# Two-layer conditioned backbone: convolution, windowed attention, gated linear recurrence, MLPs

A Trainium2 kernel in Tile, and a series of changes to it. Each change is traced through the code, then its result is given.

The kernel keeps 640 tokens of 1,024 channels in `x` and runs a convolution-plus-attention layer, an MLP, a recurrent layer and a second MLP. `product` takes both operands split into an F32R high part and a remainder and sums three of the four cross terms in PSUM, in two-bank `P2` tiles. In the attention layer `scores`, `softmax` and `emit_values` work on five pairs of blocks through sixteen `S_all` slots, and `emit_values` overwrites the queries in `qh` and `ql` with the attention output, while `filler` steps generators for the modulation matrices and one convolution between them. `layer_norm` turns the convolution results into the pairs of `cm`, and `out_proj` adds both halves into `x`. Tile derives every semaphore from the code's accesses, and a tile takes its tag's slot at its first write once an earlier tile has been released.

## The inputs

The reference program's inputs, by name, type and shape:

~~~text
x_prompt: float32 [1, 128, 1024]
x_sample: float32 [1, 512, 1024]
c: float32 [1, 1024]
cache_k: float32 [1, 1, 128, 2, 64]
cache_v: float32 [1, 1, 128, 2, 64]
state_lru: float32 [1, 1, 2, 1024]
c_ctx: float32 [1024]
w_mod: float32 [2, 1024, 6144]
b_mod: float32 [2, 6144]
norm_mix: float32 [2, 1024]
norm_ffn: float32 [2, 1024]
w_ff1: float32 [2, 1024, 4096]
w_ff2: float32 [2, 4096, 1024]
att_in: float32 [1, 1024, 1792]
att_out: float32 [1, 1024, 1024]
att_sink: float32 [1, 8]
conv_w: float32 [1, 31, 512]
conv_b: float32 [1, 512]
conv_norm_g: float32 [1, 512]
conv_norm_b: float32 [1, 512]
lru_in: float32 [1, 1024, 2048]
lru_out: float32 [1, 1024, 1024]
lru_conv_w: float32 [1, 4, 1024]
lru_conv_b: float32 [1, 1024]
lru_wa: float32 [1, 2, 8, 128, 128]
lru_ba: float32 [1, 2, 1024]
lru_wx: float32 [1, 2, 8, 128, 128]
lru_bx: float32 [1, 2, 1024]
lru_lam: float32 [1, 2, 1024]
final_norm: float32 [1024]
~~~

## The kernel

This version passes the check below.

~~~python
from contextlib import ExitStack
from itertools import count
import numpy as np
import concourse.bass as bass
import concourse.tile as tile
from concourse import mybir
from concourse._compat import with_exitstack
F32 = mybir.dt.float32
F32R = mybir.dt.float32r
AF = mybir.ActivationFunctionType
ALU = mybir.AluOpType
PSUM = bass.MemoryType.PSUM
VEC = {}
_o = 0
for _n, _w in [("cond", 16), ("norm_mix", 16), ("norm_ffn", 16), ("final_norm", 8), ("b_mod", 96),
               ("conv_w", 124), ("conv_b", 4), ("cn_g", 4), ("cn_b", 4), ("lconv_w", 32), ("lconv_b", 8),
               ("ba", 16), ("bx", 16), ("lam", 16), ("state", 16), ("sink", 8)]:
    VEC[_n] = (_o, _o + _w)
    _o += _w
NVEC = _o
KSLOT = {0: (0, 3), 1: (0, 4), 2: (1, 5), 3: (2, 5)}
MSLOT = {0: (3, 6), 1: (1, 5), 2: (1, 5), 3: (0, 3)}
SLOT = [0, 1, 3, 4]
SWAP16 = [(i + 16) % 32 for i in range(32)]
XW = 644
def hy(v):
    return v.rearrange("p (h t) -> p h t", h=2)
@with_exitstack
def backbone(ctx, tc, vecs, xT, wmod, w_att, w_ao, w_ff1, w_ff2, w_li, w_lo, w_lg, kcT, vc,
             ident_d, mask_d, rope_d, yo, nkT, nvT, nst):
    nc = tc.nc
    const = ctx.enter_context(tc.tile_pool(name="const", bufs=1))
    wp = ctx.enter_context(tc.tile_pool(name="wp", bufs=1))
    hp = ctx.enter_context(tc.tile_pool(name="hp", bufs=1))
    banks = {}
    def psum(n2, n1):
        if banks:
            banks["st"].close()
        st = banks["st"] = ctx.enter_context(ExitStack())
        for k, n in ((2, n2), (1, n1)):
            if n:
                banks[k] = st.enter_context(tc.tile_pool(name=f"ps{k}", bufs=n, space=PSUM, reuse_waits="tile"))
    def P2():
        return banks[2].tile([128, 2, 512], F32, name="p2", tag="p2")
    def P1():
        return banks[1].tile([128, 512], F32, name="p1", tag="p1")
    psum(2, 4)
    def f32(ap):
        return ap.bitcast(F32)
    def sub_lo(out, full, hi):
        nc.vector.tensor_tensor(out, full, f32(hi), op=ALU.subtract)
    vt = const.tile([128, NVEC], F32, name="vt")
    nc.sync.dma_start(vt, vecs)
    def V(name):
        a, b = VEC[name]
        return vt[:, a:b]
    ident = const.tile([128, 128], F32, name="ident")
    ones = const.tile([128, 128], F32, name="ones")
    nc.vector.memset(ones, 1.0)
    x = const.tile([128, 8, 2, 320], F32, name="x")
    R = const.tile([128, 2, 320], F32, name="R")
    def weights(ap, offset=4000):
        with tc.high_priority(offset=offset):
            raw = wp.tile([128, 1024], F32, name="wraw", tag="wraw", bufs=3)
            nc.sync.dma_start(raw, ap)
            hi = wp.tile([128, 1024], F32R, name="whi", tag="whi", bufs=3)
            nc.scalar.activation(hi, raw, AF.Copy)
            lo = wp.tile([128, 1024], F32R, name="wlo", tag="wlo", bufs=3)
            sub_lo(lo, raw, hi)
        return hi, lo
    def product(p, wh, wl, cols, rhs, wa=320, wb=320):
        n = len(cols)
        for i, (c, (rh, rl)) in enumerate(zip(cols, rhs)):
            s, e = i == 0, i == n - 1
            cs = slice(c * 128, c * 128 + 128)
            a, b = p[:, 0, 0:wa], p[:, 1, 0:wb]
            mm = nc.tensor.matmul
            mm(a, wh[:, cs], rh[:, 0, 0:wa], start=s, stop=False)
            mm(a, wh[:, cs], rl[:, 0, 0:wa], start=False, stop=False)
            mm(b, wh[:, cs], rh[:, 1, 0:wb], start=s, stop=False)
            mm(b, wh[:, cs], rl[:, 1, 0:wb], start=False, stop=False)
            mm(a, wl[:, cs], rh[:, 0, 0:wa], start=False, stop=e)
            mm(b, wl[:, cs], rh[:, 1, 0:wb], start=False, stop=e)
    def add_gated(n, p, gate):
        for s, (a, b) in enumerate(((0, 256), (256, 320))):
            v = x[:, n, :, a:b]
            nc.vector.scalar_tensor_tensor(v, p[:, :, a:b], gate[:, n, s:s + 1], v, op0=ALU.mult, op1=ALU.add)
    def newton(v, r, t):
        nc.scalar.activation(r, v, AF.Abs_reciprocal_sqrt)
        nc.scalar.activation(t, r, AF.Square)
        nc.vector.scalar_tensor_tensor(t, t, -0.5, v, op0=ALU.mult, op1=ALU.mult)
        nc.vector.scalar_tensor_tensor(r, t, 1.5, r, op0=ALU.add, op1=ALU.mult)
    SEG = ((0, 256), (256, 320))
    NM = 3
    TUNE = 6, 3, 5, 3, 3
    class Norm:
        def __init__(self, pool, S=None, shift=None):
            self.pool, self.n, self.S, self.later = pool, 0, S, []
            self.hh = hp.tile([128, 8, 2, 322], F32R if S is not None else F32, name="hh", tag="hh")
            if S is not None:
                self.hl = hp.tile([128, 8, 2, 322], F32R, name="hl", tag="hl")
            if shift is not None:
                self.shift(shift)
        def shift(self, v):
            nc.vector.tensor_copy(self.hh[:, :, 0, 320:322], v)
            sub_lo(self.hl[:, :, 0, 320:322], v, self.hh[:, :, 0, 320:322])
        def add(self, kt):
            self.scaled(kt)
            self.square(kt)
        def scaled(self, kt):
            S, hh = self.S, self.hh
            if S is None:
                f = hh[:, kt].rearrange("p h t -> p (h t)")
                for o, (a, b) in zip((hy(f[:, 0:512]), hy(f[:, 512:640])), SEG):
                    nc.scalar.activation(o, x[:, kt, :, a:b], AF.Copy, scale=V("final_norm")[:, kt:kt + 1])
            else:
                xs = self.pool.tile([128, 2, 320], F32, name="xs", tag="t", bufs=4)
                for s, (a, b) in enumerate(SEG):
                    nc.scalar.activation(hh[:, kt, :, a:b], x[:, kt, :, a:b], AF.Copy, scale=S[:, kt, s:s + 1])
                    nc.vector.tensor_scalar(xs[:, :, a:b], x[:, kt, :, a:b], S[:, kt, s:s + 1], None, op0=ALU.mult)
                sub_lo(self.hl[:, kt, :, 0:320], xs, hh[:, kt, :, 0:320])
        def square(self, kt):
            sq = self.pool.tile([128, 640], F32, name="sq", tag="t", bufs=4)
            nc.scalar.activation(sq, x[:, kt].rearrange("p h t -> p (h t)"), AF.Square)
            self.n += 1
            if self.n == 1:
                self.acc = sq
            elif self.n < 8:
                nc.vector.tensor_tensor(self.acc, self.acc, sq, op=ALU.add)
            else:
                self.last = sq
        def rstd(self):
            st = P1()
            for b in range(5):
                for i, t in enumerate((self.acc, self.last)):
                    o = (b // 2) * 320 + (b % 2) * 128
                    for rows, c in ([(slice(0, 128), t[:, o:o + 128])] if b < 4 else
                                    [(slice(0, 64), t[:, 256:320]), (slice(64, 128), t[:, 576:640])]):
                        nc.tensor.matmul(st[rows, b:b + 1], c, ones[:, 0:1], start=(i == 0), stop=(i == 1))
            v, r, t = (const.tile([128, 5], F32, name=n) for n in ("nv", "nr", "nt"))
            nc.vector.tensor_scalar(v, st[:, 0:5], 1.0 / 1024, 1e-6, op0=ALU.mult, op1=ALU.add)
            newton(v, r, t)
            return r
        def finish(self, pool):
            if self.later is None:
                return
            nc.vector.tensor_tensor(self.acc, self.acc, self.last, op=ALU.add)
            p = P2()
            for h in range(2):
                nc.tensor.matmul(p[:, h, 0:320], ones, self.acc[:, h * 320:h * 320 + 320], start=True, stop=True)
            v, t = (pool.tile([128, 2, 320], F32, name=n, tag="t", bufs=4) for n in ("nv", "nt"))
            nc.vector.tensor_scalar(v, p[:, :, 0:320], 1.0 / 1024, 1e-6, op0=ALU.mult, op1=ALU.add)
            newton(v, R, t)
            for f in self.later:
                f()
            self.later = None
        def then(self, f):
            if self.later is None:
                f()
            else:
                self.later.append(f)
        def rhs(self):
            return [(self.hh[:, k], self.hl[:, k]) for k in range(8)]
    def normed(out, p):
        for o, (a, b) in out:
            nc.vector.tensor_tensor(o, p[:, :, a:b], R[:, :, a:b], op=ALU.mult)
        bs = const.tile([128, 2], F32, name="bs", tag="bs", bufs=8)
        nc.vector.tensor_copy(bs, p[:, 0, 320:322])
        return bs
    def pairs(hh, hl, ks):
        return [(hh[:, k], hl[:, k]) for k in ks]
    mods = ExitStack()
    mp = mods.enter_context(tc.tile_pool(name="mp", bufs=1))
    base = mp.tile([128, 8, 32], F32, name="base")
    nc.gpsimd.memset(base, 0.0)
    sg = const.tile([128, 8, 2], F32, name="sg")
    cv = V("cond").rearrange("p (k s) -> p k s", s=2)
    nc.scalar.activation(sg, cv, AF.Sigmoid)
    nc.vector.tensor_tensor(base[:, :, 0:2], sg, cv, op=ALU.mult)
    MOD, SC = {}, {}
    def mod_tile(l, g):
        MOD[l, g] = const.tile([128, 16, 2], F32, name=f"mod{l}{g}")
        return P1()
    def mod_mm(p, raw, half, kt):
        for q in range(4):
            nc.tensor.matmul(p[32 * q:32 * q + 32, half * 256:half * 256 + 256], base[:, kt],
                             raw[:, q * 256:q * 256 + 256], start=(kt == 0), stop=(kt == 7))
    def mod_finish(l, g, half, p, pool):
        t = pool.tile([128, 256], F32, name="mt", tag="mt", bufs=1)
        nc.vector.transpose(out=t, in_=p[:, half * 256:half * 256 + 256])
        tv = t.rearrange("p (c j) -> p c j", j=32)
        m = MOD[l, g][:, half * 8:half * 8 + 8]
        o = (l * 3 + g) * 16 + half * 8
        nc.vector.tensor_tensor(m, tv[:, :, 0:2], V("b_mod")[:, o:o + 8, None].to_broadcast([128, 8, 2]), op=ALU.add)
        if (g, half) in ((0, 1), (2, 0)):
            nm = V("norm_mix" if g == 0 else "norm_ffn")[:, l * 8:l * 8 + 8, None].to_broadcast([128, 8, 2])
            s = const.tile([128, 8, 2], F32, name=f"sc{l}{g}")
            nc.vector.scalar_tensor_tensor(s, m, 1.0, nm, op0=ALU.add, op1=ALU.mult)
            SC[l, g] = s
    def mod_gen(l, g, pool):
        p = mod_tile(l, g)
        for half in (1, 0):
            for kt in range(8):
                raw = pool.tile([128, 1024], F32, name="mraw", tag="mraw", bufs=NM)
                nc.sync.dma_start(raw, wmod[l, g, half, kt])
                mod_mm(p, raw, half, kt)
                if kt == 7:
                    mod_finish(l, g, half, p, pool)
                yield
    fill = []
    def filler(n):
        while n and fill:
            try:
                next(fill[0])
                n -= 1
            except StopIteration:
                fill.pop(0)
    att = ExitStack()
    ap_ = att.enter_context(tc.tile_pool(name="ap", bufs=1, reuse_waits="tile"))
    inner = att.enter_context(ExitStack())
    bp = inner.enter_context(tc.tile_pool(name="bp", bufs=1, reuse_waits="tile"))
    p0 = mod_tile(0, 0)
    def first_mods(half):
        for kt in range(8):
            raw = (bp.tile([128, 1024], F32, name="mraw", tag="m", bufs=3) if kt % 2 else
                   wp.tile([128, 1024], F32, name="wraw", tag="wraw", bufs=3))
            nc.sync.dma_start(raw, wmod[0, 0, half, kt])
            mod_mm(p0, raw, half, kt)
        mod_finish(0, 0, half, p0, mp)
    first_mods(1)
    early = []
    for k in range(0, 8, 2):
        nc.sync.dma_start(x[:, k:k + 2].rearrange("p k h t -> p k (h t)"), xT[:, k:k + 2])
        if k == 6:
            early.append(weights(w_att[0], 0))
    nm = Norm(ap_, SC[0, 0])
    for k in range(8):
        nm.scaled(k)
    first_mods(0)
    for i in range(1, 3):
        early.append(weights(w_att[i], 0))
    nc.sync.dma_start(ident, ident_d)
    for k in range(8):
        nm.square(k)
    nm.shift(MOD[0, 0][:, 0:8])
    mask = bp.tile([128, 768], F32, name="mask")
    rope = bp.tile([128, 2, 512], F32, name="rope")
    kc = ap_.tile([128, 128], F32, name="kc", tag="t", bufs=4)
    vcs = ap_.tile([128, 128], F32, name="vcs", tag="t", bufs=4)
    nc.sync.dma_start(mask, mask_d)
    nc.sync.dma_start(rope, rope_d)
    nc.sync.dma_start(kc, kcT)
    nc.sync.dma_start(vcs, vc)
    qh = ap_.tile([128, 4, 640], F32R, name="qh")
    ql = ap_.tile([128, 4, 640], F32R, name="ql")
    kh = bp.tile([128, 2, 768], F32R, name="kh")
    kl = bp.tile([128, 2, 768], F32R, name="kl")
    vv = bp.tile([128, 6, 128], F32, name="vv")
    for v in (kh, kl):
        for kv in range(2):
            nc.gpsimd.memset(f32(v[64 - kv * 64:128 - kv * 64, kv]), 0.0)
    def keys(o, src):
        w = src.shape[1]
        for kv in range(2):
            r = slice(kv * 64, kv * 64 + 64)
            nc.scalar.activation(kh[r, kv, o:o + w], src[r], AF.Copy)
            sub_lo(kl[r, kv, o:o + w], src[r], kh[r, kv, o:o + w])
    keys(256, kc)
    nc.scalar.activation(vv[:, 2], vcs, AF.Copy)
    def att_unit(i, rhs):
        wh, wl = early[i] if i < len(early) else weights(w_att[i])
        p = P2()
        product(p, wh, wl, range(8), rhs, wa=322 if i else 320)
        if i == 0:
            o = p[:, 0, 320:322]
            for c, (rh, rl) in enumerate(rhs):
                cs = slice(c * 128, c * 128 + 128)
                sh, sl = rh[:, 0, 320:322], rl[:, 0, 320:322]
                nc.tensor.matmul(o, wh[:, cs], sh, start=(c == 0), stop=False)
                nc.tensor.matmul(o, wh[:, cs], sl, start=False, stop=False)
                nc.tensor.matmul(o, wl[:, cs], sh, start=False, stop=(c == 7))
        nm.finish(ap_)
        return p
    rhs = nm.rhs()
    U, Z = [], []
    def lat(t, o=0):
        return t[:, o:o + 512].rearrange("p (h t) -> p h t", h=2)
    def cxt(t, o):
        return t[:, o:o + 128].rearrange("p (h t) -> p h t", h=2)
    def conv_gen(j):
        z = Z[j]
        u = U[j]
        wv = V("conv_w")[:, j * 31:j * 31 + 31]
        nc.vector.tensor_scalar(z, u[:, 0:655], wv[:, 0:1], V("conv_b")[:, j:j + 1], op0=ALU.mult, op1=ALU.add)
        yield
        for k in range(1, 31):
            nc.vector.scalar_tensor_tensor(z, u[:, k:k + 655], wv[:, k:k + 1], z, op0=ALU.mult, op1=ALU.add)
            yield
    cwh = const.tile([128, 31], F32R, name="cwh")
    cwl = const.tile([128, 31], F32, name="cwl")
    nc.vector.tensor_copy(cwh, V("conv_w")[:, 93:124])
    sub_lo(cwl, V("conv_w")[:, 93:124], cwh)
    def conv_mm():
        uh, ul = U[3]
        pz = P2()
        pz = [pz[:, 0], pz[:, 1]]
        for k in range(31):
            dg = bp.tile([128, 2, 128], F32R, name="dg", tag="dg", bufs=2)
            for i, w in enumerate((f32(cwh), cwl)):
                nc.gpsimd.tensor_scalar(dg[:, i], ident, w[:, k:k + 1], None, op0=ALU.mult)
            for i, (d, u) in enumerate(((0, uh), (0, ul), (1, uh))):
                for p, o in zip(pz, (0, 327)):
                    nc.tensor.matmul(p[:, 0:328], dg[:, d], u[:, o + k:o + k + 328],
                                     start=(k + i == 0), stop=(k == 30 and i == 2))
            if k == 30:
                for p, a, b, o in zip(pz, (0, 328), (328, 655), (0, 1)):
                    nc.scalar.activation(Z[3][:, a:b], p[:, o:o + b - a], AF.Identity, bias=V("conv_b")[:, 3:4])
            yield
    convs = []
    def conv_step(n):
        while n and convs:
            try:
                next(convs[0])
                n -= 1
            except StopIteration:
                convs.pop(0)
    def conv_in(j):
        pa = att_unit(2 * j, rhs)
        pg = att_unit(2 * j + 1, rhs)
        ta = ap_.tile([128, 2, 320], F32, name="ta", tag="t", bufs=4)
        ba = normed([(ta, (0, 320))], pa)
        sgm = ap_.tile([128, 2, 320], F32, name="sgm", tag="t", bufs=4)
        bg = normed([(sgm, (0, 320))], pg)
        for q, (a, b) in enumerate(SEG):
            nc.scalar.activation(sgm[:, :, a:b], sgm[:, :, a:b], AF.Sigmoid, bias=bg[:, q:q + 1])
        v = [(ta[:, :, a:b], ba[:, q:q + 1], sgm[:, :, a:b]) for q, (a, b) in enumerate(SEG)]
        us = [ap_.tile([128, 685], F32R if j == 3 else F32, name="u", tag="u", bufs=5) for _ in range(1 + j // 3)]
        for u in us:
            for a, b in ((0, 15), (527, 542), (670, 685)):
                nc.gpsimd.memset(f32(u[:, a:b]) if j == 3 else u[:, a:b], 0.0)
        for i, (x0, b0, g0) in enumerate(v):
            if j < 3:
                o = lat(us[0], 15) if i == 0 else cxt(us[0], 542)
                nc.vector.scalar_tensor_tensor(o, x0, b0, g0, op0=ALU.add, op1=ALU.mult)
            else:
                nc.vector.scalar_tensor_tensor(x0, x0, b0, g0, op0=ALU.add, op1=ALU.mult)
                oh, ol = (lat(u, 15) if i == 0 else cxt(u, 542) for u in us)
                nc.scalar.activation(oh, x0, AF.Copy)
                sub_lo(ol, x0, oh)
        Z.append(ap_.tile([128, 655], F32, name=f"z{j}", tag=f"z{j}"))
        if j < 3:
            U.append(us[0])
            convs.append(conv_gen(j))
        else:
            U.append(us)
    def unpack(p):
        t = ap_.tile([128, 640], F32, name="qkv", tag="t", bufs=4)
        bs = normed([(lat(t), SEG[0]), (cxt(t, 512), SEG[1])], p)
        for q, (a, b) in enumerate(((0, 512), (512, 640))):
            nc.scalar.activation(t[:, a:b], t[:, a:b], AF.Identity, bias=bs[:, q:q + 1])
        return t
    def rotate(t):
        t1 = bp.tile([128, 512], F32, name="rt1", tag="m", bufs=3)
        nc.vector.stream_shuffle(t1, t[:, 0:512], SWAP16)
        nc.vector.tensor_tensor(t1, t1, rope[:, 1], op=ALU.mult)
        nc.vector.tensor_tensor(t[:, 0:512], t[:, 0:512], rope[:, 0], op=ALU.mult)
        nc.vector.tensor_tensor(t[:, 0:512], t[:, 0:512], t1, op=ALU.add)
    def key():
        t = unpack(att_unit(8, rhs))
        nc.sync.dma_start(nkT, t[:, 512:640])
        keys(640, t[:, 512:640])
        rotate(t)
        keys(0, t[:, 0:256])
        keys(384, t[:, 256:512])
    def value():
        t = unpack(att_unit(9, rhs))
        nc.sync.dma_start(nvT, t[:, 512:640])
        return t
    def turn(t):
        p = P2()
        for b in range(5):
            nc.tensor.transpose(p[:, b // 4, (b % 4) * 128:(b % 4) * 128 + 128], t[:, b * 128:b * 128 + 128], ident)
        pv = p.rearrange("p k (s d) -> p k s d", d=128)
        for k, i, s0, s1 in ((0, 0, 0, 2), (0, 2, 3, 5), (1, 0, 5, 6)):
            nc.scalar.activation(vv[:, s0:s1], pv[:, k, i:i + s1 - s0], AF.Copy)
    def query(c):
        t = unpack(att_unit(10 + c, rhs))
        rotate(t)
        nc.scalar.activation(qh[:, c], t, AF.Copy)
        sub_lo(ql[:, c], t, qh[:, c])
    conv_in(0)
    conv_in(1)
    key()
    v = value()
    query(0)
    query(1)
    turn(v)
    query(2)
    query(3)
    conv_in(2)
    conv_in(3)
    fill.append(mod_gen(0, 1, mp))
    sink = V("sink")
    S_all = [hp.tile([128, 8, 512], F32, name="S", tag=t) for t in ("hl", "hh")]
    slot = count()
    class Block:
        def __init__(self, n, kv):
            self.n, self.kv = n, kv
            if n < 4:
                (k0, k1), (m0, m1) = KSLOT[n], MSLOT[n]
                self.K = kh[:, kv, k0 * 128:k1 * 128], kl[:, kv, k0 * 128:k1 * 128]
                self.vs = list(range(k0, k1))
            else:
                m0, m1 = 0, 1
                self.K = kh[:, kv, 640:768], kl[:, kv, 640:768]
                self.vs = [5]
            self.N = 128 * (m1 - m0)
            self.mask = mask[:, m0 * 128:m1 * 128]
            self.qs = slice(n * 128, n * 128 + 128)
        def scores(self):
            qs, N, kv = self.qs, self.N, self.kv
            KH, KL = self.K
            self.mx = bp.tile([128, 4], F32, name="mx", tag="mx", bufs=2)
            self.ss = bp.tile([128, 4], F32, name="ss", tag="ss", bufs=2)
            self.es = bp.tile([128, 4], F32, name="es", tag="es", bufs=2)
            self.S = []
            for g in range(4):
                p = P1()
                o = p[:, 0:N]
                nc.tensor.matmul(o, qh[:, g, qs], KH, start=True, stop=False)
                nc.tensor.matmul(o, qh[:, g, qs], KL, start=False, stop=False)
                nc.tensor.matmul(o, ql[:, g, qs], KH, start=False, stop=True)
                i = next(slot) % 16
                s = S_all[i // 8][:, i % 8]
                nc.vector.tensor_tensor_reduce(out=s[:, :N], in0=o, in1=self.mask, scale=0.125,
                                               scalar=sink[:, kv * 4 + g:kv * 4 + g + 1],
                                               op0=ALU.add, op1=ALU.max, accum_out=self.mx[:, g:g + 1])
                self.S.append(s)
        def softmax(self):
            N, kv, mx, ss, es, S = self.N, self.kv, self.mx, self.ss, self.es, self.S
            nc.vector.tensor_scalar(mx, mx, -1.0, None, op0=ALU.mult)
            nc.vector.tensor_tensor(es, sink[:, kv * 4:kv * 4 + 4], mx, op=ALU.add)
            for g in range(4):
                nc.scalar.activation(S[g][:, :N], S[g][:, :N], AF.Exp, bias=mx[:, g:g + 1], scale=1.0,
                                     accum_out=ss[:, g:g + 1])
            nc.scalar.activation(es, es, AF.Exp)
            nc.vector.tensor_tensor(ss, ss, es, op=ALU.add)
            nc.vector.reciprocal(ss, ss)
            for g in range(4):
                nc.scalar.activation(S[g][:, :N], S[g][:, :N], AF.Copy, scale=ss[:, g:g + 1])
    def emit_values(n):
        pair = blocks[n]
        pav = P1()
        vs = pair[0].vs
        for j, sl in enumerate(vs):
            th = bp.tile([128, 2, 512], F32, name="th", tag="m", bufs=3)
            pt = P2()
            for b in pair:
                for g in range(4):
                    nc.tensor.transpose(pt[:, b.kv, g * 128:g * 128 + 128], b.S[g][:, j * 128:j * 128 + 128], ident)
            nc.scalar.activation(th, pt, AF.Copy)
            for b in pair:
                c = slice(b.kv * 64, b.kv * 64 + 64)
                nc.tensor.matmul(pav[c], vv[:, sl, c], th[:, b.kv], start=(j == 0), stop=(j == len(vs) - 1))
        pv4 = pav.rearrange("p (g t) -> p g t", g=4)
        qs = pair[0].qs
        nc.scalar.activation(qh[:, :, qs], pv4, AF.Copy)
        sub_lo(ql[:, :, qs], pv4, qh[:, :, qs])
    cm = []
    def layer_norm():
        zs = ((0, 512), (527, 655))
        zb = lambda b: 527 if b == 4 else b * 128
        def total(t):
            acc = ap_.tile([128, 685], F32, name="zsum", tag="u", bufs=5)
            nc.vector.tensor_tensor(acc[:, 0:655], t[0], t[1], op=ALU.add)
            for v in t[2:]:
                nc.vector.tensor_tensor(acc[:, 0:655], acc[:, 0:655], v, op=ALU.add)
            return acc
        acc = total(Z)
        yield
        pm = [P1(), P1()]
        for p, (a, b) in zip(pm, zs):
            nc.tensor.matmul(p[:, 0:b - a], ones, acc[:, a:b], start=True, stop=True)
        SQ = []
        for j in range(4):
            for p, (a, b) in zip(pm, zs):
                nc.vector.scalar_tensor_tensor(Z[j][:, a:b], p[:, 0:b - a], -1.0 / 512, Z[j][:, a:b],
                                               op0=ALU.mult, op1=ALU.add)
            sq = ap_.tile([128, 685], F32, name="zsq", tag="u", bufs=5)
            nc.scalar.activation(sq[:, 0:655], Z[j], AF.Square)
            SQ.append(sq)
            if j:
                nc.vector.tensor_tensor(SQ[0][:, 0:655], SQ[0][:, 0:655], sq[:, 0:655], op=ALU.add)
        yield
        pv = [P1(), P1()]
        v = ap_.tile([128, 640], F32, name="lv", tag="t", bufs=4)
        r = ap_.tile([128, 640], F32, name="lr", tag="t", bufs=4)
        t = ap_.tile([128, 640], F32, name="lt", tag="t", bufs=4)
        for p, (a, b), o in zip(pv, zs, (0, 512)):
            nc.tensor.matmul(p[:, 0:b - a], ones, SQ[0][:, a:b], start=True, stop=True)
            nc.vector.tensor_scalar(v[:, o:o + b - a], p[:, 0:b - a], 1.0 / 512, 1e-6, op0=ALU.mult, op1=ALU.add)
        newton(v, r, t)
        yield
        for j in range(4):
            s32 = ap_.tile([128, 2, 320], F32, name="s32", tag="t", bufs=4)
            for o, (a, b), (c0, c1) in zip((0, 512), zs, SEG):
                zv = Z[j][:, a:b]
                nc.vector.tensor_tensor(zv, zv, r[:, o:o + b - a], op=ALU.mult)
                nc.scalar.activation(s32[:, :, c0:c1], hy(zv), AF.Silu,
                                     bias=V("cn_b")[:, j:j + 1], scale=V("cn_g")[:, j:j + 1])
            mh = ap_.tile([128, 2, 320], F32R, name="mh", tag="u", bufs=5)
            ml = ap_.tile([128, 2, 320], F32R, name="ml", tag=f"z{j}")
            nc.scalar.activation(mh, s32, AF.Copy)
            sub_lo(ml, s32, mh)
            cm.append((mh, ml))
    blocks = [[Block(n, kv) for kv in range(2)] for n in (4, 0, 1, 2, 3)]
    def out_proj(w, i, rhs, add):
        wh, wl = weights(w[i])
        for h in range(2):
            p = P2()
            product(p, wh, wl, [2 * k + h for k in range(4)], rhs)
            add(2 * (i % 4) + h, p)
    def add_plain(n, p):
        for h, a, b, xh, xa in ((0, 0, 256, 0, 0), (0, 256, 320, 1, 0), (1, 0, 192, 1, 64)):
            v = x[:, n, xh, xa:xa + b - a]
            nc.vector.scalar_tensor_tensor(v, p[:, h, a:b], G[:, n, 0:1], v, op0=ALU.mult, op1=ALU.add)
        v = x[:, n, :, 256:320]
        nc.vector.scalar_tensor_tensor(v, hy(p[:, 1, 192:320]), G[:, n, 1:2], v, op0=ALU.mult, op1=ALU.add)
    qr = [(hy(qh[:, g]), hy(ql[:, g])) for g in range(4)]
    ln = layer_norm()
    fill.append(conv_mm())
    fill.append(mod_gen(0, 2, mp))
    F1, F2, F3, CS, L0 = TUNE
    filler(F1)
    for i, pair in enumerate(blocks):
        for b in pair:
            b.scores()
            filler(F2)
        if i:
            emit_values(i - 1)
        for b in pair:
            b.softmax()
        if i == CS:
            conv_step(200)
        filler(F3)
        if i >= L0:
            next(ln, None)
    conv_step(200)
    emit_values(4)
    filler(100)
    for _ in ln:
        pass
    psum(3, 2)
    G = MOD[0, 1][:, 0:8]
    for t in range(4):
        out_proj(w_ao, t, qr, add_plain)
    nm = Norm(ap_, SC[0, 2], MOD[0, 1][:, 8:16])
    def add_norm(n, p):
        add_gated(n, p, G)
        nm.add(n)
    for t in range(4):
        out_proj(w_ao, 4 + t, cm, add_norm)
    att.close()
    def mlp(l, pre, gate, pool, nfill, nxt):
        rhs = pre.rhs()
        def square(p):
            r = pool.tile([128, 2, 320], F32, name="fr", tag="t", bufs=4)
            bs = normed([(r, (0, 320))], p)
            for q, (a, b) in enumerate(SEG):
                nc.scalar.activation(r[:, :, a:b], r[:, :, a:b], AF.Relu, bias=bs[:, q:q + 1])
            fh = pool.tile([128, 2, 320], F32R, name="fh", tag="fh", bufs=10)
            nc.scalar.activation(fh, r, AF.Square)
            nc.vector.tensor_tensor(r, r, r, op=ALU.mult)
            fl = pool.tile([128, 2, 320], F32R, name="fl", tag="fl", bufs=10)
            sub_lo(fl, r, fh)
            hid.append((fh, fl))
        for G4 in range(4):
            hid = []
            for f in range(8):
                wh, wl = weights(w_ff1[l, G4 * 8 + f])
                p = P2()
                product(p, wh, wl, range(8), rhs, wa=322)
                pre.finish(pool)
                pre.then(lambda p=p: square(p))
                filler(nfill)
            if G4 == 3:
                nrm = nxt()
            for n in range(8):
                wh, wl = weights(w_ff2[l, G4 * 8 + n])
                p = P2()
                product(p, wh, wl, range(8), hid)
                add_gated(n, p, gate)
                if G4 == 3:
                    nrm.add(n)
                filler(nfill)
        return nrm
    with ExitStack() as ff:
        pool = ff.enter_context(tc.tile_pool(name="ff0", bufs=1, reuse_waits="tile"))
        for g in range(3):
            fill.append(mod_gen(1, g, pool))
        nm = mlp(0, nm, MOD[0, 2][:, 8:16], pool, 1,
                 lambda: Norm(pool, SC[1, 0], MOD[1, 0][:, 0:8]))
    mods.close()
    lru = ExitStack()
    lp = lru.enter_context(tc.tile_pool(name="lp", bufs=1, reuse_waits="tile"))
    sp = const.tile([128, 16], F32, name="sp")
    sp4 = const.tile([128, 16], F32, name="sp4")
    z2 = const.tile([128, 16], F32, name="z2")
    pl = const.tile([128, 16], F32, name="pl")
    lam = V("lam")
    nc.vector.tensor_scalar(pl, lam, -1.0, None, op0=ALU.mult)
    nc.vector.tensor_tensor(sp, pl, lam, op=ALU.min)
    nc.scalar.activation(sp, sp, AF.Sigmoid)
    nc.vector.tensor_scalar(z2, sp, -1.0, 2.0, op0=ALU.mult, op1=ALU.add)
    nc.vector.reciprocal(z2, z2)
    nc.vector.tensor_tensor(sp, sp, z2, op=ALU.mult)
    nc.vector.tensor_tensor(z2, sp, sp, op=ALU.mult)
    poly = const.tile([128, 16], F32, name="poly")
    nc.vector.tensor_scalar(poly, z2, 1.0 / 19, 1.0 / 17, op0=ALU.mult, op1=ALU.add)
    for k in range(7, -1, -1):
        nc.vector.tensor_tensor(poly, poly, z2, op=ALU.mult)
        nc.vector.tensor_scalar(poly, poly, 1.0 / (2 * k + 1), None, op0=ALU.add)
    nc.vector.scalar_tensor_tensor(sp, poly, 2.0, sp, op0=ALU.mult, op1=ALU.mult)
    nc.vector.scalar_tensor_tensor(sp, pl, 0.0, sp, op0=ALU.max, op1=ALU.add)
    nc.vector.tensor_scalar(sp4, sp, 4.0, None, op0=ALU.mult)
    nc.vector.tensor_scalar(sp, sp, -4.0, None, op0=ALU.mult)
    hb = const.tile([128, 32], F32, name="hb")
    nc.vector.tensor_scalar(hb[:, 0:16], V("ba"), 0.5, None, op0=ALU.mult)
    nc.vector.tensor_scalar(hb[:, 16:32], V("bx"), 0.5, None, op0=ALU.mult)
    nst_t = const.tile([128, 16], F32, name="nst_t")
    rhs = nm.rhs()
    T = {}
    def lt(name, bufs, w=XW, dt=F32):
        return lp.tile([128, w], dt, name=name, tag=name, bufs=bufs)
    def rec(j):
        wh, wl = weights(w_li[(j // 4) * 8 + j % 4])
        p = P2()
        product(p, wh, wl, range(8), rhs, wa=322)
        nm.finish(lp)
        nm.then(lambda: conv4(j, p))
    def conv4(j, p):
        t = lp.tile([128, 2, 320], F32, name="rt", tag="t", bufs=4)
        bs = normed([(t, (0, 320))], p)
        rp = lt("rp", 2, 648)
        for a, b in ((0, 1), (513, 515), (643, 648)):
            nc.gpsimd.memset(rp[:, a:b], 0.0)
        for q, (o, (a, b)) in enumerate(zip((lat(rp, 1), cxt(rp, 515)), SEG)):
            nc.scalar.activation(o, t[:, :, a:b], AF.Identity, bias=bs[:, q:q + 1])
        xc = lt("xc", 5)
        wv = V("lconv_w")[:, j * 4:j * 4 + 4]
        nc.vector.tensor_scalar(xc, rp[:, 0:XW], wv[:, 0:1], V("lconv_b")[:, j:j + 1], op0=ALU.mult, op1=ALU.add)
        for k in range(1, 4):
            nc.vector.scalar_tensor_tensor(xc, rp[:, k:k + XW], wv[:, k:k + 1], xc, op0=ALU.mult, op1=ALU.add)
        xh = lt("xh", 2, dt=F32R)
        nc.scalar.activation(xh, xc, AF.Copy)
        xl = lt("xl", 2, dt=F32R)
        sub_lo(xl, xc, xh)
        T[j] = dict(xc=xc, xh=xh, xl=xl)
    GW = {}
    def gates(j):
        if j % 2 == 0:
            GW[0] = weights(w_lg[j // 2])
        wh, wl = GW[0]
        d = T[j]
        pr_ = [(hy(d["xh"]), hy(d["xl"]))]
        for dr in range(2):
            for w, n in enumerate(("ra", "ib")):
                p = P2()
                product(p, wh, wl, [(j % 2) * 4 + dr * 2 + w], pr_, wa=322, wb=322)
                t = lt(n, 4)
                c = w * 16 + dr * 8 + j
                nc.scalar.activation(hy(t), p[:, :, 0:322], AF.Tanh, bias=hb[:, c:c + 1], scale=0.5)
                d[n, dr] = t
    def gate_br(j):
        wh, wl = weights(w_li[(j // 4) * 8 + 4 + j % 4])
        p = P2()
        product(p, wh, wl, range(8), rhs, wa=322)
        g = lt("gt", 4, 640)
        T[j]["gb"] = normed([(hy(g), (0, 320))], p)
        T[j]["g"] = g
    def decay(js):
        for j in js:
            d = T[j]
            for dr in range(2):
                c = slice(dr * 8 + j, dr * 8 + j + 1)
                r, i = d["ra", dr], d["ib", dr]
                t = lt("tt", 4)
                nc.scalar.activation(t, r, AF.Tanh, scale=sp4[:, c], bias=sp4[:, c])
                nc.scalar.activation(r, r, AF.Exp, scale=sp[:, c], bias=sp[:, c])
                a2 = lt("a2", 1)
                nc.scalar.activation(a2, r, AF.Square)
                nc.vector.scalar_tensor_tensor(t, a2, 1.0, t, op0=ALU.add, op1=ALU.mult)
                nc.vector.scalar_tensor_tensor(i, i, 1.0, d["xc"], op0=ALU.add, op1=ALU.mult)
                d["t", dr] = t
    def scans(js):
        for j in js:
            for dr in range(2):
                t = T[j]["t", dr]
                nc.scalar.activation(t, t, AF.Sqrt, scale=0.25)
        for j in js:
            d = T[j]
            for dr in range(2):
                t, i, a = d["t", dr], d["ib", dr], d["ra", dr]
                nc.vector.tensor_tensor(i, t, i, op=ALU.mult)
                h0 = V("state")[:, dr * 8 + j:dr * 8 + j + 1]
                for lo_, hi_, init in ((0, 512, h0), (514, 642, 0.0)):
                    if dr == 0:
                        v = slice(lo_, hi_)
                    else:
                        v = slice(hi_ - 1, lo_ - 1 if lo_ else None, -1)
                    nc.vector.tensor_tensor_scan(t[:, v], a[:, v], i[:, v], init, op0=ALU.mult, op1=ALU.add)
                e = 641 if dr == 0 else 514
                nc.gpsimd.tensor_copy(nst_t[:, dr * 8 + j:dr * 8 + j + 1], t[:, e:e + 1])
            f, b = d["t", 0], d["t", 1]
            hs = lp.tile([128, 2, 320], F32, name="hs", tag="t", bufs=4)
            nc.vector.tensor_tensor(hs[:, :, 0:256], lat(f), lat(b), op=ALU.add)
            nc.vector.tensor_tensor(hs[:, :, 256:320], cxt(f, 514), cxt(b, 514), op=ALU.add)
            d["hs"] = hs
    Y0 = [(lp.tile([128, 2, 320], F32R, name=f"yh{j}"), lp.tile([128, 2, 320], F32R, name=f"yl{j}")) for j in range(4)]
    Y1 = []
    def Yf(j):
        if j < 4:
            return Y0[j]
        Y1.append((lp.tile([128, 2, 320], F32R, name="y1h", tag="ra", bufs=4),
                   lp.tile([128, 2, 320], F32R, name="y1l", tag="ib", bufs=4)))
        return Y1[-1]
    def merge(js):
        for j in js:
            g = hy(T[j]["g"])
            for q, (a, b) in enumerate(SEG):
                nc.scalar.activation(g[:, :, a:b], g[:, :, a:b], AF.Gelu_apprx_tanh, bias=T[j]["gb"][:, q:q + 1])
        for j in js:
            g = hy(T[j]["g"])
            nc.vector.tensor_tensor(g, g, T[j]["hs"], op=ALU.mult)
            yh, yl = Yf(j)
            nc.scalar.activation(yh, g, AF.Copy)
            sub_lo(yl, g, yh)
    G = MOD[1, 1][:, 0:8]
    gated = lambda n, p: add_gated(n, p, G)
    rec(0)
    rec(1)
    rec(2)
    gates(0)
    rec(3)
    gates(1)
    decay([0, 1])
    gate_br(0)
    gates(2)
    scans([0, 1])
    gate_br(1)
    gates(3)
    rec(4)
    merge([0, 1])
    decay([2, 3])
    rec(5)
    scans([2, 3])
    gate_br(2)
    gates(4)
    gate_br(3)
    rec(6)
    gates(5)
    merge([2, 3])
    decay([4, 5])
    rec(7)
    gates(6)
    gate_br(4)
    scans([4, 5])
    gates(7)
    gate_br(5)
    decay([6, 7])
    gate_br(6)
    scans([6, 7])
    gate_br(7)
    merge([4, 5, 6, 7])
    nc.sync.dma_start(nst, nst_t)
    for t in range(4):
        out_proj(w_lo, t, Y0, gated)
    nm = Norm(lp, SC[1, 2], MOD[1, 1][:, 8:16])
    def add_norm(n, p):
        add_gated(n, p, G)
        nm.add(n)
    for t in range(4):
        out_proj(w_lo, 4 + t, Y1, add_norm)
    lru.close()
    with ExitStack() as ff:
        pool = ff.enter_context(tc.tile_pool(name="ff1", bufs=1, reuse_waits="tile"))
        nm = mlp(1, nm, MOD[1, 2][:, 8:16], pool, 0, lambda: Norm(pool))
        r = nm.rstd()
        for b in range(5):
            p = P2()
            for kt in range(8):
                o = p[:, kt // 4, (kt % 4) * 128:(kt % 4) * 128 + 128]
                f = nm.hh[:, kt].rearrange("p h t -> p (h t)")
                nc.tensor.transpose(o, f[:, b * 128:b * 128 + 128], ident)
            o = wp.tile([128, 1024], F32, name="yo", tag="wraw", bufs=3)
            nc.scalar.activation(o[:, 0:512], p[:, 0], AF.Copy, scale=r[:, b:b + 1])
            nc.vector.tensor_scalar(o[:, 512:1024], p[:, 1], r[:, b:b + 1], None, op0=ALU.mult)
            nc.sync.dma_start(yo[b], o)
def _cols(v, n):
    return v.reshape(n, 128).T
def _units(w):
    k, n = w.shape
    return w.reshape(k // 1024, 8, 128, n // 128, 128).transpose(0, 3, 2, 1, 4).reshape(-1, 128, 1024)
def _halves(w):
    return w.reshape(2, 4, 128, 4, 2, 128).transpose(0, 3, 2, 1, 4, 5).reshape(8, 128, 1024)
def _tables():
    m = np.zeros((128, 6, 128), np.float32)
    a = np.arange(128)[:, None]
    b = np.arange(128)[None, :]
    m[:, 1] = np.where(b >= a, 0.0, -8e30)
    m[:, 4] = np.where(b <= a, 0.0, -8e30)
    inv = np.float32(10000.0) ** (-np.arange(16, dtype=np.float32) / np.float32(16))
    t = np.arange(512)
    rope = np.zeros((128, 2, 512), np.float32)
    for p in range(128):
        d = p % 64
        pos = (t // 64 if d < 32 else t % 64).astype(np.float32)
        ang = pos * inv[d % 16]
        rope[p, 0] = np.cos(ang)
        rope[p, 1] = np.sin(ang) if d % 32 >= 16 else -np.sin(ang)
    return np.eye(128, dtype=np.float32), m.reshape(128, 768), rope
def _layout(i):
    D = 1024
    x = np.concatenate([i["x_sample"][0], i["x_prompt"][0]], 0)
    order = np.concatenate([np.arange(256), 512 + np.arange(64), 256 + np.arange(256), 576 + np.arange(64)])
    xT = x[order].T.reshape(8, 128, 640).transpose(1, 0, 2)
    cond = np.stack([i["c"][0], i["c_ctx"]], -1).reshape(8, 128, 2).transpose(1, 0, 2).reshape(128, 16)
    two = lambda v, n: v.reshape(2 * n, 128).T
    parts = dict(
        cond=cond, norm_mix=two(i["norm_mix"], 8), norm_ffn=two(i["norm_ffn"], 8),
        final_norm=_cols(i["final_norm"], 8), b_mod=i["b_mod"].reshape(96, 128).T,
        conv_w=i["conv_w"][0].reshape(31, 4, 128).transpose(2, 1, 0).reshape(128, 124),
        conv_b=_cols(i["conv_b"][0], 4), cn_g=_cols(i["conv_norm_g"][0], 4), cn_b=_cols(i["conv_norm_b"][0], 4),
        lconv_w=i["lru_conv_w"][0].reshape(4, 8, 128).transpose(2, 1, 0).reshape(128, 32),
        lconv_b=_cols(i["lru_conv_b"][0], 8), ba=two(i["lru_ba"][0], 8), bx=two(i["lru_bx"][0], 8),
        lam=two(i["lru_lam"][0], 8), state=two(i["state_lru"][0, 0], 8),
        sink=np.broadcast_to(i["att_sink"][0][None, :], (128, 8)))
    vecs = np.concatenate([parts[n] for n in VEC], 1)
    wmod = i["w_mod"].reshape(2, 8, 128, 3, 2, 8, 4, 32).transpose(0, 3, 4, 1, 2, 6, 5, 7).reshape(2, 3, 2, 8, 128, 1024)
    w = i["att_in"][0]
    cols = []
    for j in range(4):
        cols += [768 + j * 128 + np.arange(128), 1280 + j * 128 + np.arange(128)]
    cols += [512 + np.arange(128), 640 + np.arange(128)]
    heads = []
    for c in range(4):
        heads += [c * 64 + np.arange(64), (c + 4) * 64 + np.arange(64)]
    w_att = _units(w[:, np.concatenate(cols + heads)])
    rows = np.concatenate(heads + [512 + np.arange(512)])
    w_ao = _halves(i["att_out"][0][rows])
    w_ff1 = np.stack([_units(i["w_ff1"][l]) for l in range(2)])
    w_ff2 = np.stack([_units(i["w_ff2"][l]) for l in range(2)])
    ch = [8, 9, 10, 11, 0, 1, 2, 3, 12, 13, 14, 15, 4, 5, 6, 7]
    w_li = _units(i["lru_in"][0])[ch]
    w_lo = _halves(i["lru_out"][0])
    lg = np.stack([i["lru_wa"][0], i["lru_wx"][0]])
    w_lg = lg.reshape(2, 2, 4, 2, 128, 128).transpose(2, 4, 3, 1, 0, 5).reshape(4, 128, 1024)
    kcT = i["cache_k"][0, 0].reshape(128, 128).T
    vc = i["cache_v"][0, 0].reshape(128, 128)
    ident, mask, rope = _tables()
    return dict(vecs=vecs, xT=xT, wmod=wmod, w_att=w_att, w_ao=w_ao, w_ff1=w_ff1, w_ff2=w_ff2, w_li=w_li,
                w_lo=w_lo, w_lg=w_lg, kcT=kcT, vc=vc, ident=ident, mask=mask, rope=rope), order
_OUTS = [("y", (5, 128, 1024)), ("nkT", (128, 128)), ("nvT", (128, 128)), ("nst", (128, 16))]
def kernel(**inputs):
    import concourse.bacc as _bacc
    import concourse.tile as _tile
    from concourse.bass_utils import run_bass_kernel_spmd as _run
    arrs, order = _layout({k: np.asarray(v) for k, v in inputs.items()})
    nc = _bacc.Bacc("TRN2", target_bir_lowering=False, num_devices=1)
    arrays, args = {}, []
    for name, a in arrs.items():
        a = np.ascontiguousarray(a)
        arrays["in_" + name] = a
        args.append(nc.dram_tensor("in_" + name, a.shape, mybir.dt.from_np(a.dtype), kind="ExternalInput").ap())
    for name, shape in _OUTS:
        args.append(nc.dram_tensor("out_" + name, shape, F32, kind="ExternalOutput").ap())
    with _tile.TileContext(nc) as tc:
        backbone(tc, *args)
    r = _run(nc, [arrays], core_ids=[0]).results[0]
    y = np.asarray(r["out_y"]).reshape(640, 1024)
    nk = np.asarray(r["out_nkT"]).T.reshape(1, 1, 128, 2, 64)
    nv = np.asarray(r["out_nvT"]).T.reshape(1, 1, 128, 2, 64)
    st = np.asarray(r["out_nst"]).T.reshape(1, 1, 2, 1024)
    return (np.ascontiguousarray(y[512:])[None], np.ascontiguousarray(y[:512])[None],
            np.ascontiguousarray(nk), np.ascontiguousarray(nv), np.ascontiguousarray(st))
~~~

## The check

Each version is built for the chip and then run in the instruction-level simulator with its race detector on. The run must end, and the outputs must be finite and agree with the reference within bounds. A version can fail by a data race (a PSUM bank conflict among them), a semaphore race, a deadlock, NaN or inf, wrong values, a read of memory that it has not written, or a refusal by the build. The simulator fills memory that was never written with NaN and refuses most reads of bytes that still belong to an earlier tile. Tile gives a tile its slot at its first write; tiles of one tag take their slots in the order in which the code first writes them, while other ready work may be reordered; a deadlock over slots is found when the kernel is built.

## Change 1, to the kernel above

~~~diff
--- before.py
+++ after.py
@@ -86,13 +86,14 @@
             v = x[:, n, :, a:b]
             nc.vector.scalar_tensor_tensor(v, p[:, :, a:b], gate[:, n, s:s + 1], v, op0=ALU.mult, op1=ALU.add)
     def newton(v, r, t):
-        nc.scalar.activation(r, v, AF.Abs_reciprocal_sqrt)
+        nc.scalar.activation(t, v, AF.Sqrt)
+        nc.vector.reciprocal(r, t)
         nc.scalar.activation(t, r, AF.Square)
         nc.vector.scalar_tensor_tensor(t, t, -0.5, v, op0=ALU.mult, op1=ALU.mult)
         nc.vector.scalar_tensor_tensor(r, t, 1.5, r, op0=ALU.add, op1=ALU.mult)
     SEG = ((0, 256), (256, 320))
     NM = 3
-    TUNE = 6, 3, 5, 3, 3
+    TUNE = 6, 3, 5, 3, 9
     class Norm:
         def __init__(self, pool, S=None, shift=None):
             self.pool, self.n, self.S, self.later = pool, 0, S, []
@@ -307,7 +308,7 @@
         for k in range(31):
             dg = bp.tile([128, 2, 128], F32R, name="dg", tag="dg", bufs=2)
             for i, w in enumerate((f32(cwh), cwl)):
-                nc.gpsimd.tensor_scalar(dg[:, i], ident, w[:, k:k + 1], None, op0=ALU.mult)
+                nc.scalar.activation(dg[:, i], ident, AF.Copy, scale=w[:, k:k + 1])
             for i, (d, u) in enumerate(((0, uh), (0, ul), (1, uh))):
                 for p, o in zip(pz, (0, 327)):
                     nc.tensor.matmul(p[:, 0:328], dg[:, d], u[:, o + k:o + k + 328],
@@ -347,7 +348,7 @@
                 oh, ol = (lat(u, 15) if i == 0 else cxt(u, 542) for u in us)
                 nc.scalar.activation(oh, x0, AF.Copy)
                 sub_lo(ol, x0, oh)
-        Z.append(ap_.tile([128, 655], F32, name=f"z{j}", tag=f"z{j}"))
+        Z.append(ap_.tile([128, 655], F32, name=f"z{j}"))
         if j < 3:
             U.append(us[0])
             convs.append(conv_gen(j))
@@ -401,7 +402,7 @@
     conv_in(3)
     fill.append(mod_gen(0, 1, mp))
     sink = V("sink")
-    S_all = [hp.tile([128, 8, 512], F32, name="S", tag=t) for t in ("hl", "hh")]
+    S_all = hp.tile([128, 10, 512], F32, name="S", tag="hl")
     slot = count()
     class Block:
         def __init__(self, n, kv):
@@ -430,8 +431,7 @@
                 nc.tensor.matmul(o, qh[:, g, qs], KH, start=True, stop=False)
                 nc.tensor.matmul(o, qh[:, g, qs], KL, start=False, stop=False)
                 nc.tensor.matmul(o, ql[:, g, qs], KH, start=False, stop=True)
-                i = next(slot) % 16
-                s = S_all[i // 8][:, i % 8]
+                s = S_all[:, next(slot) % 10]
                 nc.vector.tensor_tensor_reduce(out=s[:, :N], in0=o, in1=self.mask, scale=0.125,
                                                scalar=sink[:, kv * 4 + g:kv * 4 + g + 1],
                                                op0=ALU.add, op1=ALU.max, accum_out=self.mx[:, g:g + 1])
@@ -466,7 +466,8 @@
         qs = pair[0].qs
         nc.scalar.activation(qh[:, :, qs], pv4, AF.Copy)
         sub_lo(ql[:, :, qs], pv4, qh[:, :, qs])
-    cm = []
+    mhl = hp.tile([128, 2, 4, 2, 320], F32R, name="mhl", tag="hh")
+    mh, ml = mhl[:, 0], mhl[:, 1]
     def layer_norm():
         zs = ((0, 512), (527, 655))
         zb = lambda b: 527 if b == 4 else b * 128
@@ -508,11 +509,8 @@
                 nc.vector.tensor_tensor(zv, zv, r[:, o:o + b - a], op=ALU.mult)
                 nc.scalar.activation(s32[:, :, c0:c1], hy(zv), AF.Silu,
                                      bias=V("cn_b")[:, j:j + 1], scale=V("cn_g")[:, j:j + 1])
-            mh = ap_.tile([128, 2, 320], F32R, name="mh", tag="u", bufs=5)
-            ml = ap_.tile([128, 2, 320], F32R, name="ml", tag=f"z{j}")
-            nc.scalar.activation(mh, s32, AF.Copy)
-            sub_lo(ml, s32, mh)
-            cm.append((mh, ml))
+            nc.scalar.activation(mh[:, j], s32, AF.Copy)
+            sub_lo(ml[:, j], s32, mh[:, j])
     blocks = [[Block(n, kv) for kv in range(2)] for n in (4, 0, 1, 2, 3)]
     def out_proj(w, i, rhs, add):
         wh, wl = weights(w[i])
@@ -527,6 +525,7 @@
         v = x[:, n, :, 256:320]
         nc.vector.scalar_tensor_tensor(v, hy(p[:, 1, 192:320]), G[:, n, 1:2], v, op0=ALU.mult, op1=ALU.add)
     qr = [(hy(qh[:, g]), hy(ql[:, g])) for g in range(4)]
+    cm = pairs(mh, ml, range(4))
     ln = layer_norm()
     fill.append(conv_mm())
     fill.append(mod_gen(0, 2, mp))
@@ -536,12 +535,12 @@
         for b in pair:
             b.scores()
             filler(F2)
-        if i:
-            emit_values(i - 1)
         for b in pair:
             b.softmax()
         if i == CS:
             conv_step(200)
+        if i:
+            emit_values(i - 1)
         filler(F3)
         if i >= L0:
             next(ln, None)
~~~

The change shrinks `S_all` to ten slots, runs `softmax` before `emit_values`, moves the `cm` data into `mhl`, and alters `newton`, the `dg` engine and `TUNE`. Two things are to be checked: whether each `S_all` slot keeps its probabilities until `emit_values` has transposed them, and whether `mhl` and the next `Norm`'s `hh` can take the `"hh"` slot in turn.

Each pair of blocks draws eight numbers from `next(slot) % 10`. Pair 0 fills slots 0 to 7, and its `softmax` leaves the probabilities there. At `i == 1` the `scores` of pair 1 write slots 8, 9, 0, 1, 2, 3, 4, 5, and its `softmax` follows. Only then does `emit_values(0)` transpose pair 0's `b.S[g]`. Tile keeps these accesses in code order, so there is no race, but slots 0 to 5 now hold pair 1's probabilities. All four groups of `kv` 0 and two groups of `kv` 1 are lost. The same six-slot overlap spoils pairs 1, 2 and 3; only pair 4 is intact.

The `"hh"` tag passes from the first `Norm` to `mhl`, first written after the loop because `L0` is 9, and then to the next `hh`. That tile's first write, in `shift`, waits for 192 matmuls on `cm`. They need weights and `P2` banks emptied by `add_gated`, not `hh`, so this place holds.

The wrong probabilities are multiplied with `vv`, stored in `qh` and `ql`, and projected into `x`: finite but wrong values.

Verdict: it gives wrong values.

Result: the version gave wrong values.

~~~text
output 0 (1, 128, 1024): relative error 1.925e-01 (under 2e-2 is asked for); farthest at (0, 111, 711): 0.9958696961402893 for -0.7526100277900696
output 1 (1, 512, 1024): relative error 1.354e-01 (under 2e-2 is asked for); farthest at (0, 173, 480): -1.5468741655349731 for -3.4237823486328125
output 2 (1, 1, 128, 2, 64): relative error 5.736e-07 (under 2e-2 is asked for); farthest at (0, 0, 27, 0, 26): 4.766265869140625 for 4.766270637512207
output 3 (1, 1, 128, 2, 64): relative error 5.958e-07 (under 2e-2 is asked for); farthest at (0, 0, 67, 0, 2): 2.473628282546997 for 2.473623514175415
output 4 (1, 1, 2, 1024): relative error 1.526e-01 (under 2e-2 is asked for); farthest at (0, 0, 0, 183): 1.847452998161316 for 4.977188587188721
~~~

## Change 2, to the kernel above

~~~diff
--- before.py
+++ after.py
@@ -279,7 +279,6 @@
                 nc.tensor.matmul(o, wh[:, cs], sh, start=(c == 0), stop=False)
                 nc.tensor.matmul(o, wh[:, cs], sl, start=False, stop=False)
                 nc.tensor.matmul(o, wl[:, cs], sh, start=False, stop=(c == 7))
-        nm.finish(ap_)
         return p
     rhs = nm.rhs()
     U, Z = [], []
@@ -302,12 +301,11 @@
     sub_lo(cwl, V("conv_w")[:, 93:124], cwh)
     def conv_mm():
         uh, ul = U[3]
-        pz = P2()
-        pz = [pz[:, 0], pz[:, 1]]
+        pz = [P1(), P1()]
         for k in range(31):
-            dg = bp.tile([128, 2, 128], F32R, name="dg", tag="dg", bufs=2)
+            dg = bp.tile([128, 2, 128], F32R, name="dg", tag="dg", bufs=3)
             for i, w in enumerate((f32(cwh), cwl)):
-                nc.gpsimd.tensor_scalar(dg[:, i], ident, w[:, k:k + 1], None, op0=ALU.mult)
+                nc.scalar.activation(dg[:, i], ident, AF.Copy, scale=w[:, k:k + 1])
             for i, (d, u) in enumerate(((0, uh), (0, ul), (1, uh))):
                 for p, o in zip(pz, (0, 327)):
                     nc.tensor.matmul(p[:, 0:328], dg[:, d], u[:, o + k:o + k + 328],
~~~

The change removes `nm.finish(ap_)` from `att_unit`, gives `conv_mm` two `P1` tiles instead of one `P2`, and builds `dg` on the scalar engine with three buffers. Two things are to be checked: whether `R` is written before `normed` reads it in the attention layer, and whether the four `P1` banks suffice for `pz` beside `scores`, `emit_values` and `mod_gen`.

The deleted call is what ran `newton(v, R, t)` for the attention layer. The 14 `normed` calls in `conv_in` and `unpack` now multiply by `R[:, :, a:b]` before its first write, which moves to `pre.finish(pool)` in `mlp`. That is a fault. For `pz`, code order holds at most three `P1` tiles at once: two `pz` beside one `scores` tile or `pav`, or two `pm` beside `mod_gen(0, 2)`. Four banks suffice.

What is met first lies in `bp`. A `dg` tile takes 2 × 128 × 4 = 1,024 bytes per partition, and `bufs=3` adds one. `bp` then needs 12,288 for `"m"`, 3,072 `mask`, 4,096 `rope`, 12,288 `kh` and `kl`, 3,072 `vv`, 3,072 `dg` and 192 statistics: 38,080 bytes. Beneath it `const` takes 27,872, `wp` 36,864, `hp` 41,216, `mp` 14,336 and `ap` 54,976. The sum is 213,344.

The Trainium skill's SBUF page leaves about 208 KiB, 212,992 bytes, so `bp` does not fit. Pools are sized as `backbone` is traced; the reads of `R` come up only when scheduled or run.

Verdict: the build refuses it.

Result: the version was refused by the build.

~~~text
ValueError: Not enough space for pool "bp" with 37.1875 kb per partition, max_allocated=0 in MemoryType.SB. There was 36.6875 kb per partition left
  Pool allocated at kernel.py:221
  line 876, in kernel: backbone(tc, *args)
~~~

## Change 3, to the kernel above

~~~diff
--- before.py
+++ after.py
@@ -44,7 +44,7 @@
         return banks[2].tile([128, 2, 512], F32, name="p2", tag="p2")
     def P1():
         return banks[1].tile([128, 512], F32, name="p1", tag="p1")
-    psum(2, 4)
+    psum(3, 2)
     def f32(ap):
         return ap.bitcast(F32)
     def sub_lo(out, full, hi):
@@ -86,13 +86,14 @@
             v = x[:, n, :, a:b]
             nc.vector.scalar_tensor_tensor(v, p[:, :, a:b], gate[:, n, s:s + 1], v, op0=ALU.mult, op1=ALU.add)
     def newton(v, r, t):
-        nc.scalar.activation(r, v, AF.Abs_reciprocal_sqrt)
+        nc.scalar.activation(t, v, AF.Sqrt)
+        nc.vector.reciprocal(r, t)
         nc.scalar.activation(t, r, AF.Square)
         nc.vector.scalar_tensor_tensor(t, t, -0.5, v, op0=ALU.mult, op1=ALU.mult)
         nc.vector.scalar_tensor_tensor(r, t, 1.5, r, op0=ALU.add, op1=ALU.mult)
     SEG = ((0, 256), (256, 320))
     NM = 3
-    TUNE = 6, 3, 5, 3, 3
+    TUNE = 6, 3, 5, 3, 9
     class Norm:
         def __init__(self, pool, S=None, shift=None):
             self.pool, self.n, self.S, self.later = pool, 0, S, []
@@ -302,12 +303,11 @@
     sub_lo(cwl, V("conv_w")[:, 93:124], cwh)
     def conv_mm():
         uh, ul = U[3]
-        pz = P2()
-        pz = [pz[:, 0], pz[:, 1]]
+        pz = [P1(), P1()]
         for k in range(31):
             dg = bp.tile([128, 2, 128], F32R, name="dg", tag="dg", bufs=2)
             for i, w in enumerate((f32(cwh), cwl)):
-                nc.gpsimd.tensor_scalar(dg[:, i], ident, w[:, k:k + 1], None, op0=ALU.mult)
+                nc.scalar.activation(dg[:, i], ident, AF.Copy, scale=w[:, k:k + 1])
             for i, (d, u) in enumerate(((0, uh), (0, ul), (1, uh))):
                 for p, o in zip(pz, (0, 327)):
                     nc.tensor.matmul(p[:, 0:328], dg[:, d], u[:, o + k:o + k + 328],
@@ -347,7 +347,7 @@
                 oh, ol = (lat(u, 15) if i == 0 else cxt(u, 542) for u in us)
                 nc.scalar.activation(oh, x0, AF.Copy)
                 sub_lo(ol, x0, oh)
-        Z.append(ap_.tile([128, 655], F32, name=f"z{j}", tag=f"z{j}"))
+        Z.append(ap_.tile([128, 655], F32, name=f"z{j}"))
         if j < 3:
             U.append(us[0])
             convs.append(conv_gen(j))
@@ -454,11 +454,11 @@
         vs = pair[0].vs
         for j, sl in enumerate(vs):
             th = bp.tile([128, 2, 512], F32, name="th", tag="m", bufs=3)
-            pt = P2()
             for b in pair:
+                pt = P1()
                 for g in range(4):
-                    nc.tensor.transpose(pt[:, b.kv, g * 128:g * 128 + 128], b.S[g][:, j * 128:j * 128 + 128], ident)
-            nc.scalar.activation(th, pt, AF.Copy)
+                    nc.tensor.transpose(pt[:, g * 128:g * 128 + 128], b.S[g][:, j * 128:j * 128 + 128], ident)
+                nc.scalar.activation(th[:, b.kv], pt, AF.Copy)
             for b in pair:
                 c = slice(b.kv * 64, b.kv * 64 + 64)
                 nc.tensor.matmul(pav[c], vv[:, sl, c], th[:, b.kv], start=(j == 0), stop=(j == len(vs) - 1))
@@ -466,7 +466,8 @@
         qs = pair[0].qs
         nc.scalar.activation(qh[:, :, qs], pv4, AF.Copy)
         sub_lo(ql[:, :, qs], pv4, qh[:, :, qs])
-    cm = []
+    mhl = hp.tile([128, 2, 4, 2, 320], F32R, name="mhl", tag="hh")
+    mh, ml = mhl[:, 0], mhl[:, 1]
     def layer_norm():
         zs = ((0, 512), (527, 655))
         zb = lambda b: 527 if b == 4 else b * 128
@@ -508,11 +509,8 @@
                 nc.vector.tensor_tensor(zv, zv, r[:, o:o + b - a], op=ALU.mult)
                 nc.scalar.activation(s32[:, :, c0:c1], hy(zv), AF.Silu,
                                      bias=V("cn_b")[:, j:j + 1], scale=V("cn_g")[:, j:j + 1])
-            mh = ap_.tile([128, 2, 320], F32R, name="mh", tag="u", bufs=5)
-            ml = ap_.tile([128, 2, 320], F32R, name="ml", tag=f"z{j}")
-            nc.scalar.activation(mh, s32, AF.Copy)
-            sub_lo(ml, s32, mh)
-            cm.append((mh, ml))
+            nc.scalar.activation(mh[:, j], s32, AF.Copy)
+            sub_lo(ml[:, j], s32, mh[:, j])
     blocks = [[Block(n, kv) for kv in range(2)] for n in (4, 0, 1, 2, 3)]
     def out_proj(w, i, rhs, add):
         wh, wl = weights(w[i])
@@ -527,6 +525,7 @@
         v = x[:, n, :, 256:320]
         nc.vector.scalar_tensor_tensor(v, hy(p[:, 1, 192:320]), G[:, n, 1:2], v, op0=ALU.mult, op1=ALU.add)
     qr = [(hy(qh[:, g]), hy(ql[:, g])) for g in range(4)]
+    cm = pairs(mh, ml, range(4))
     ln = layer_norm()
     fill.append(conv_mm())
     fill.append(mod_gen(0, 2, mp))
@@ -536,12 +535,12 @@
         for b in pair:
             b.scores()
             filler(F2)
-        if i:
-            emit_values(i - 1)
         for b in pair:
             b.softmax()
         if i == CS:
             conv_step(200)
+        if i:
+            emit_values(i - 1)
         filler(F3)
         if i >= L0:
             next(ln, None)
~~~

The change opens with `psum(3, 2)`, moves `pz` and `pt` to `P1`, puts the `cm` data in `mhl`, runs `softmax` before `emit_values`, and alters `newton`, the `dg` engine and `TUNE`. Two things are to be checked: whether two `P1` banks let `conv_mm`, `scores`, `emit_values` and `mod_gen` all progress, and whether `mhl` takes the `"hh"` slot only after `S_all[1]`'s last read.

`psum(3, 2)` fills eight banks: three pairs and two singles. `mod_gen(0, 1)` runs 16 `filler` steps on one `P1` bank while pair 0's `scores` use the other. Step 17 first writes both `pz`. Later `scores` tiles then wait, but `conv_mm` needs `dg`, `ident`, `U[3]` and `Z[3]`, none behind a `P1` tile, so its 31 steps proceed as ready work and the `AF.Identity` activations free both banks. In `emit_values` each `pt` is freed by its copy into `th`, so `pav` and one `pt` fit. A `pt` waiting on `mod_gen(0, 2)` waits on loads and matmuls that need no further bank. `layer_norm` runs after `filler(100)`, with two `pm`, then two `pv`.

`S_all[1]` holds pairs 1 and 3 and is last read in `emit_values(3)`. `L0` is 9, so the first write of `mhl` follows `emit_values(4)`. The next `hh` waits for 192 matmuls on `cm`, which need `P2` tiles emptied by `add_gated`, not `hh`. Sixteen slots keep pair `i` until pair `i + 2`, after `emit_values(i)`. `newton` refines a square root's reciprocal by the same step.

Verdict: it passes the check.

Result: the version passed the check.
